# A change to a kernel

A Trainium2 kernel in Tile for eight cores. Each change is traced through the code before it is run; then its result is given, and at the end why.

## The inputs

From the reference program:

~~~python
D_MODEL = 1024
BATCH = 1
SEQ = 256
DEPTH = 2
CTX_LEN = 256
GRID_W = 64
N_DIFF_HEADS = 4
DIFF_HEAD_DIM = 64
DIFF_V_DIM = 2 * DIFF_HEAD_DIM
DIFF_WIDTH = N_DIFF_HEADS * DIFF_V_DIM
ROPE_FREQS = DIFF_HEAD_DIM // 4
ROPE_THETA = 10000.0
Q_BLOCK = 128
POOL_WINDOWS = (2, 4, 8, 16)
N_POOL_GROUPS = len(POOL_WINDOWS)
POOL_GROUP_DIM = D_MODEL // 8
POOL_WIDTH = N_POOL_GROUPS * POOL_GROUP_DIM
MIX_WIDTH = DIFF_WIDTH + POOL_WIDTH
MIX_IN_WIDTH = 3 * DIFF_WIDTH + POOL_WIDTH
CONV_WIDTH = 31
CONV_CH = D_MODEL
D_FF = 2816
N_MOD = 9
N_EVEN = (DEPTH + 1) // 2
N_ODD = DEPTH // 2
ALPHA = (2.0 * DEPTH) ** 0.25
BETA = (8.0 * DEPTH) ** -0.25
FFN_HALF = 0.5
LN_EPS = 1e-5
kernel_name = 'hybrid_diffattn_pool_conformer_dit'
_first_inputs = setup_float32
~~~

The reference program's inputs, by name, type and shape, before any split over the cores:

~~~text
x: bfloat16 [1, 256, 1024]
c: bfloat16 [1, 1024]
ctx: bfloat16 [1, 256, 1024]
c_ctx: bfloat16 [1024]
w_ada: bfloat16 [2, 1024, 9216]
b_ada: bfloat16 [2, 9216]
ln_g: bfloat16 [2, 3, 1024]
ln_b: bfloat16 [2, 3, 1024]
w_ffn_in: bfloat16 [2, 2, 1024, 5632]
w_ffn_out: bfloat16 [2, 2, 2816, 1024]
w_mix_in: bfloat16 [1, 1024, 2048]
w_mix_out: bfloat16 [1, 1024, 1024]
lam_q1: bfloat16 [1, 64]
lam_k1: bfloat16 [1, 64]
lam_q2: bfloat16 [1, 64]
lam_k2: bfloat16 [1, 64]
subln_g: bfloat16 [1, 128]
w_pool: bfloat16 [1, 4, 128, 128]
pool_scale: bfloat16 [1, 512]
w_c1: bfloat16 [1, 1024, 2048]
b_c1: bfloat16 [1, 2048]
w_dw: bfloat16 [1, 31, 1024]
b_dw: bfloat16 [1, 1024]
conv_ln_g: bfloat16 [1, 1024]
conv_ln_b: bfloat16 [1, 1024]
w_c2: bfloat16 [1, 1024, 1024]
b_c2: bfloat16 [1, 1024]
~~~

## The kernel

This version passes the check below. Parts that the changes do not touch are left out, as marked.

~~~python
import math
from contextlib import ExitStack
import ml_dtypes
import numpy as np
import concourse.bass as bass
from concourse import mybir
F32 = mybir.dt.float32
I32 = mybir.dt.int32
BF = mybir.dt.bfloat16
ALU = mybir.AluOpType
AF = mybir.ActivationFunctionType
AX = mybir.AxisListType
G8 = [list(range(8))]
ALPHA = math.sqrt(2.0)
EPS = 1e-5
LAM0 = 0.8 - 0.6
RM, RB, RC = 1594946432.0, -2.2533779, 2.28256796
def input_shard_spec():
    return {"w_ffn_out": (None, None, ("core_a", "core_b", "hbm"), None)}
def _rope_tables():
    t = np.arange(256)
    pos = np.stack([t // 64, t % 64]).astype(np.float32)
    inv = (np.float32(10000.0) ** (-np.arange(16, dtype=np.float32) / np.float32(16))).astype(np.float32)
    p = np.arange(128)
    axis, pair, f = (p // 32) % 2, (p // 16) % 2, p % 16
    ang = pos[axis] * inv[f][:, None]
    rot = np.zeros((128, 128), np.float32)
    src = np.where(pair == 0, p + 16, p - 16)
    rot[src, p] = np.where(pair == 0, -1.0, 1.0)
    return np.cos(ang).astype(np.float32), np.sin(ang).astype(np.float32), rot
def _pool_bands():
    out = np.zeros((8, 2, 128, 128), np.float32)
    for r in range(8):
        win, half = (2, 4, 8, 16)[r % 4], r // 4
        for c in range(128):
            pos = half * 128 + c
            lo, hi = max(pos - win // 2, 0), min(pos - win // 2 + win, 256)
            col = np.zeros(256, np.float32)
            col[lo:hi] = 1.0 / (hi - lo)
            col[pos] -= 1.0
            out[r, :, :, c] = col.reshape(2, 128)
    return out
def kernel(tc, ins, outs):
# ... lines 44 to 51 left out
    ET = mybir.EngineType
    with ExitStack() as es:
# ... lines 54 to 56 left out
        py = es.enter_context(tc.psum_pool(name="py", bufs=2))
        pz = es.enter_context(tc.psum_pool(name="pz", bufs=2))
        pst = es.enter_context(tc.psum_pool(name="pst", bufs=1))
        def T(shape, dt, name):
            return sb.tile(shape, dt, name=name)
        def PS(shape, dt=F32, name="mm"):
            return pm.tile(shape, dt, name=name, tag="mm")
        def bc(ap, n):
            return ap.unsqueeze(2).to_broadcast([ap.shape[0], ap.shape[1], n])
        def bk(ap, k):
            return ap.unsqueeze(1).to_broadcast([ap.shape[0], k, ap.shape[1]])
        def mrg(ap):
            return ap.rearrange("p k c t -> p k (c t)")
        V, A, PE = nc.vector, nc.scalar, nc.tensor
        m0 = T([128, 16, 2], F32, "m0")
        m1a = T([128, 24, 2], F32, "m1a")
        m1b = T([128, 32, 2], F32, "m1b")
        m2 = T([128, 72, 2], F32, "m2")
        evs = [[T([128, 9, 4, 16], BF, f"ev{i}_{h}") for h in range(2)] for i in range(4)]
        a2as = [[T([128, 8, 4, 16], BF, f"a2a{i}_{h}") for h in range(2)] for i in range(4)]
        rsr = [T([128, 8, 16], F32, f"rsr{i}") for i in range(4)]
        mixr = T([128, 8, 2, 16], BF, "mixr")
        convr = T([128, 8, 2, 16], BF, "convr")
        outr = [[T([128, 256], BF, f"outr{i}_{q}") for q in range(4)] for i in range(2)]
        cc = es.enter_context(tc.collective(
            replica_groups=G8,
            shared_outs=[t[:] for t in [m0, m1a, m1b, m2, mixr, convr] + rsr + sum(outr + evs + a2as, [])],
            sems=64))
        es.enter_context(tc.manual_schedule(engines={ET.PE, ET.SP, ET.DVE, ET.Activation, ET.Pool}))
        nsem = [0]
        def sem():
            nsem[0] += 1
            return cc.sems[nsem[0] - 1]
        def allgather(dst, src, pat):
            s = sem()
            inc = cc.remote_dma_broadcast_einops(dst, src, remote_sem=s, repeat=pat)
            cc.wait_inc(s, inc, acquire=[dst])
        def alltoall(dst, src, pat):
            s = sem()
            inc = cc.remote_dma_broadcast_einops(dst, src, remote_sem=s, rearrange=pat)
            cc.wait_inc(s, inc, acquire=[dst])
        def ek(i, k):
            return evs[i][k // 4][:, 0:8, k % 4, :]
        def ekx(i, k):
            return evs[i][k // 4][:, :, k % 4, :]
        def put_shift(i, b):
            for h in range(2):
                V.tensor_copy(out=evs[i][h][:, 8], in_=bc(b[:, 4 * h:4 * h + 4], 16))
# ... lines 105 to 118 left out
        adA = wk.tile([128, 8, 1152], BF, name="adA", tag="ada", bufs=1)
        ad0, ad1a, ad1b = adA[:, :, 0:256], adA[:, :, 256:640], adA[:, :, 640:1152]
        xcs = wk.tile([128, 2, 2, 1024], BF, name="xcs", tag="big8", bufs=1)
        xs, cs = xcs[:, 0], xcs[:, 1]
        ada, ba = ins["w_ada"], ins["b_ada"]
        def ada_src(l, off, n):
            return ada[l].rearrange("(k p) n -> p k n", p=128)[:, :, bass.ds(pid * n + off, n)]
        def dma(out, in_, after=None):
            d = nc.sync.dma_start(out=out, in_=in_)
            if after is not None:
                tc.add_manual_dep(d.ins, after.ins.name,
                                  mybir.DependencyInfo(mybir.DependencyClass.Sync, mybir.DependencyReason.DATA),
                                  reason="release this group of loads")
            return d
        dma(xs[:, 0], ins["x"][0, 0:128, :])
        for kk in range(0, 8, 4):
            dma(ad0[:, kk:kk + 4, :], ada_src(0, 0, 256)[:, kk:kk + 4])
        def ba_rows(st, r, l, off, n):
            dma(st[r:r + n, :], ba[l, bass.ds(pid * n * 128 + off, n * 128)].rearrange("(r f) -> r f", f=128))
# ... lines 138 to 140 left out
        class Ffn:
            def __init__(self, l, i):
                self.w1 = wk.tile([128, 8, 2, 352], BF, name="w1", tag="w1", bufs=3)
                self.w2 = wk.tile([128, 3, 1024], BF, name="w2", tag="w2", bufs=3)
                self.src = ins["w_ffn_in"][l, i].rearrange("(k p) (g n) -> p k g n", p=128, g=2)[:, :, :, bass.ds(pid * 352, 352)]
                self.so = ins["w_ffn_out"][l, i]
            def load1(self, kk, g, after=None):
                dma(self.w1[:, kk:kk + 4, g, :], self.src[:, kk:kk + 4, g, :], after)
            def load2(self, after=None):
                dma(self.w2[:, 0:2, :], self.so[0:256, :].rearrange("(j p) n -> p j n", p=128), after)
                dma(self.w2[0:96, 2, :], self.so[256:352, :])
            def load(self, after=None):
                for i, (kk, g) in enumerate(((0, 0), (4, 0), (0, 1), (4, 1))):
                    self.load1(kk, g, after if i == 0 else None)
                self.load2()
        W = [Ffn(0, 0)]
# ... lines 157 to 164 left out
        V.memset(junk[:], 0.0)
        def warm(n):
            ps = PS([128, 512])
            for _ in range(n):
                PE.matmul(ps[:], lhsT=junk[:, 0:128], rhs=junk[:], start=True, stop=True)
        def rsqrt(rs, v, tmp):
            y, h = tmp
            V.tensor_scalar(out=y.bitcast(I32), in0=v.bitcast(I32), scalar1=-0.5, scalar2=RM, op0=ALU.mult, op1=ALU.add)
            yield
            V.tensor_tensor(out=h, in0=y, in1=y, op=ALU.mult)
            yield
            V.tensor_tensor(out=h, in0=h, in1=v, op=ALU.mult)
            yield
            yield V.scalar_tensor_tensor(out=h, in0=h, scalar=RB, in1=h, op0=ALU.add, op1=ALU.mult)
            Norm.rs_op[0] = V.scalar_tensor_tensor(out=rs, in0=h, scalar=RC, in1=y, op0=ALU.add, op1=ALU.mult)
# ... lines 180 to 189 left out
        class ModVec:
            def __init__(self, adw, ntile, bias, dst, pool=None):
                self.adw, self.n, self.bias, self.dst = adw, ntile, bias, dst
                self.ps = (pool or pm).tile([128, ntile, 2], F32, name="mod", tag="z" if pool else "mm")
            def mm(self, lo, hi):
                for t in range(lo, hi):
                    for k in range(8):
                        PE.matmul(self.ps[:, t, :], lhsT=self.adw[:, k, t * 128:(t + 1) * 128], rhs=silc[:, :, k],
                                  start=(k == 0), stop=(k == 7))
            def send(self):
                loc = wk.tile([128, self.n, 2], F32, name="mloc", tag=f"mloc{self.n}", bufs=1)
                r = V.tensor_tensor(out=loc[:], in0=self.ps[:], in1=bc(self.bias, 2), op=ALU.add)
                allgather(self.dst[:].rearrange("p (r t) s -> p r t s", r=8), loc[:], "R p t s -> S p R t s")
                return r
        def modvec(adw, ntile, bias, dst):
            mod = ModVec(adw, ntile, bias, dst)
            mod.mm(0, ntile)
            return mod.send()
        s0 = T([128, 8, 2], F32, "s0")
        def to_T(src, a, hi=None, lo=None):
            ps = [pool.tile([128, 4, 128], BF, name="xT", tag=tag) for pool, tag in (lo or (pm, "mm"), hi or (py, "y"))]
            for k in range(8):
                PE.transpose(ps[k // 4][:, k % 4, :], src[:, a, k * 128:(k + 1) * 128], ident)
            return ps
        def mod_in(xt, s):
            hm = wk.tile([128, 8, 128], BF, name="hm", tag="hm", bufs=4)
            for k in range(4):
                V.tensor_scalar(out=hm[:, k, :], in0=xt[0][:, k, :], scalar1=s0[:, k, s:s + 1], scalar2=m0[:, k, s:s + 1],
                                op0=ALU.mult, op1=ALU.add)
            for k in range(4, 8):
                A.activation(hm[:, k, :], xt[1][:, k - 4, :], AF.Identity, bias=m0[:, k, s:s + 1], scale=s0[:, k, s:s + 1])
            return hm
        def own_resid(xt, name, hs=(0, 1), h=None):
            if h is None:
                h = T([128, 8, 16], F32, name)
            for i in hs:
                V.tensor_scalar(out=h[:, 4 * i:4 * i + 4], in0=xt[i][:, :, bass.ds(pidv * 16, 16)], scalar1=ALPHA, scalar2=None, op0=ALU.mult)
            return h
        gt = T([128, 5, 8], F32, "gt")
        def gate(idx, src_ap, mul):
            V.tensor_scalar(out=gt[:, idx, :], in0=src_ap, scalar1=mul, scalar2=None, op0=ALU.mult)
            return gt[:, idx, :]
        class Chunk:
            def __init__(self, rhs, w, recv, rs=None, shift=False):
                self.rhs, self.w, self.recv, self.rs, self.shift = rhs, w, recv, rs, shift
            def g_mm(self, j, gu, ks=range(8)):
                m = 96 if j == 2 else 128
                if j == 0 and gu == 0 and 0 in ks:
                    self.a = wk.tile([128, 3, 128], BF, name="act", tag="act")
                    self.ps = {}
                if gu == 0 and 0 in ks:
                    self.ps[j] = PS([128, 2, 144 if self.shift else 128])
                for k in ks:
                    PE.matmul(self.ps[j][0:m, gu, :], lhsT=self.w.w1[:, k, gu, j * 128:j * 128 + m], rhs=self.rhs(k),
                              start=(gu == 0 and k == 0), stop=(k == 7), skip_group_check=True)
            def silu(self, j):
                m = 96 if j == 2 else 128
                if j == 0:
                    self.sl, self.sc = {}, {}
                self.sl[j] = wk.tile([128, 128], F32, name="sl", tag="sl", bufs=3)
                if self.rs is None:
                    A.activation(self.sl[j][0:m, :], self.ps[j][0:m, 0, :], AF.Silu)
                    return
                if self.shift:
                    if j == 0:
                        self.w.bias = wk.tile([128, 3, 2], F32, name="bw", tag="bw")
                    V.tensor_copy(out=self.w.bias[0:m, j, :], in_=self.ps[j][0:m, :, 128])
                self.sc[j] = wk.tile([128, 2, 128], F32, name="sc", tag="sc", bufs=3)
                V.tensor_tensor(out=self.sc[j][0:m], in0=self.ps[j][0:m, :, 0:128], in1=bk(self.rs[0:m], 2), op=ALU.mult)
                A.activation(self.sl[j][0:m, :], self.sc[j][0:m, 0, :], AF.Silu, bias=self.w.bias[0:m, j, 0:1])
            def mul(self, j):
                m = 96 if j == 2 else 128
                if self.rs is None:
                    V.tensor_tensor(out=self.a[0:m, j, :], in0=self.sl[j][0:m, :], in1=self.ps[j][0:m, 1, :], op=ALU.mult)
                else:
                    V.scalar_tensor_tensor(out=self.a[0:m, j, :], in0=self.sc[j][0:m, 1, :], scalar=self.w.bias[0:m, j, 1:2],
                                           in1=self.sl[j][0:m, :], op0=ALU.add, op1=ALU.mult)
            def mm1x(self, j):
                for ks in (range(4), range(4, 8)):
                    for gu in range(2):
                        self.g_mm(j, gu, ks)
            def mm1(self, j, mul=True):
                self.mm1x(j)
                self.silu(j)
                if mul:
                    self.mul(j)
            def mm2(self, js, ds=range(8)):
                if 0 in js and 0 in ds:
                    self.ys = [py.tile([128, 4, 128], F32, name="y", tag="y") for _ in range(2)]
                for j in js:
                    for d in ds:
                        m = 96 if j == 2 else 128
                        self.end = PE.matmul(self.ys[d // 4][:, d % 4, :], lhsT=self.w.w2[0:m, j, d * 128:(d + 1) * 128], rhs=self.a[0:m, j, :],
                                             start=(j == 0 and d % 4 == 0), stop=(j == 2), skip_group_check=True)
            def send(self, mid=None):
                s = sem()
                inc = 0
                for hh in range(2):
                    if hh == 1 and mid is not None:
                        mid()
                    part = wk.tile([128, 8, 4, 16], BF, name="part", tag=f"part{hh}")
                    self.sent = A.copy(out=part[:], in_=self.ys[hh][:].rearrange("p k (s t) -> p s k t", s=8))
                    inc += cc.remote_dma_broadcast_einops(self.recv[hh][:], part[:], remote_sem=s, rearrange="R p S k t -> S p R k t")
                cc.wait_inc(s, inc, acquire=[t[:] for t in self.recv])
            def fold_mm(self):
                self.zt = pz.tile([128, 8, 16], F32, name="z", tag="z")
                for h in range(2):
                    for r in range(8):
                        PE.matmul(self.zt[:, 4 * h:4 * h + 4, :].rearrange("p k t -> p (k t)"), lhsT=ident,
                                  rhs=self.recv[h][:, r].rearrange("p k t -> p (k t)"), start=(r == 0), stop=(r == 7))
            def fold_vec(self, g, hres, hook=None):
                self.ln = Norm(self.zt[:], 16, g, hres, hook)
        class Norm:
            rs_op = [None]
            def __init__(self, y, n, g=None, hres=None, hook=None):
                self.n = n
                self.zbq = wk.tile([128, 8, 2, n], BF, name="zbq", tag=f"zbq{n}")
# ... lines 307 to 312 left out
                t = wk.tile([128, 8, n], F32, name="zt", tag=f"zt{n}")
                z = wk.tile([128, 8, n], F32, name="zs", tag=f"zs{n}")
# ... lines 315 to 321 left out
            def stats(self):
                n = self.n
                self.st = pst.tile([128, 2, n], F32, name="st", tag="st")
                for k in range(8):
                    PE.matmul(self.st[:].rearrange("p i t -> p (i t)"), lhsT=ones[:], rhs=self.zbq[:, k].rearrange("p i t -> p (i t)"),
                              start=(k == 0), stop=(k == 7))
            def center(self):
                n = self.n
                q = wk.tile([128, 4, n], F32, name="nq", tag=f"nq{n}", bufs=4)
                self.q = [q[:, i, :] for i in range(4)]
                self.rs = self.q[1]
                self.zc = wk.tile([128, 8, n], F32, name="zc", tag=f"zc{n}", bufs=4 if n == 16 else 1)
            def mu(self):
                V.tensor_copy(out=self.q[3], in_=self.st[:, 0, :])
            def mu2(self):
                V.tensor_tensor(out=self.q[2], in0=self.q[3], in1=self.q[3], op=ALU.mult)
            def var(self):
                V.scalar_tensor_tensor(out=self.q[0], in0=self.st[:, 1, :], scalar=EPS, in1=self.q[2], op0=ALU.add, op1=ALU.subtract)
            def sub(self):
                V.tensor_tensor(out=self.zc[:], in0=self.z, in1=bk(self.st[:, 0, :], 8), op=ALU.subtract)
            def norm(self, g, hooks=()):
                hooks = dict(hooks)
                self.last = hooks.pop(4, None)
                n = self.n
                self.center()
                self.zg = wk.tile([128, 8, n], F32, name="zg", tag=f"zg{n}", bufs=2 if n == 16 else 1)
                self.mu()
                self.sub()
                self.mu2()
                self.var()
                for i, _ in enumerate(rsqrt(self.rs, self.q[0], self.q[2:4])):
                    if i == 1:
                        V.tensor_tensor(out=self.zg[:], in0=self.zc[:], in1=bc(g, n), op=ALU.mult)
                    if i in hooks:
                        hooks[i]()
            def out(self, o, b, then=(None, None)):
                hs = (slice(0, 4), slice(4, 8))
                for h in hs:
                    V.tensor_tensor(out=self.zg[:, h], in0=self.zg[:, h], in1=bk(self.rs, 4), op=ALU.mult)
                if self.last is not None:
                    self.last()
                for h, f in zip(hs, then):
                    self.done = V.tensor_tensor(out=o[:, h], in0=self.zg[:, h], in1=bc(b[:, h], self.n), op=ALU.add)
                    if f is not None:
                        f()
            def again(self, o, g, b, eng):
                n = self.n
                eng.tensor_tensor(out=self.zc[:], in0=self.zc[:], in1=bc(g, n), op=ALU.mult)
                eng.tensor_tensor(out=self.zc[:], in0=self.zc[:], in1=bk(self.rs, 8), op=ALU.mult)
                eng.tensor_tensor(out=o, in0=self.zc[:], in1=bc(b, n), op=ALU.add)
            def send_early(self, gb, ev, rsd, hook=None):
                hm = wk.tile([128, 8, self.n], BF, name="hmo", tag=f"hmo{self.n}")
                self.center()
                gain = lambda h: V.tensor_tensor(out=hm[:, 4 * h:4 * h + 4], in0=self.zc[:, 4 * h:4 * h + 4], in1=bc(gb[0][:, 4 * h:4 * h + 4], self.n), op=ALU.mult)
                self.sub()
                self.mu()
                for h, f in enumerate((self.mu2, self.var)):
                    gain(h)
                    allgather(ev[h][:, 0:8], hm[:, 4 * h:4 * h + 4], "R p k t -> S p R k t")
                    if h == 0 and hook is not None:
                        hook()
                    f()
                for _ in rsqrt(self.rs, self.q[0], self.q[2:4]):
                    pass
                self.done = self.rs_op[0]
                return lambda: allgather(rsd[:], self.rs, "R p t -> S p R t")
            def send(self, gb, ev, hooks=()):
                hm = wk.tile([128, 8, self.n], BF, name="hmo", tag=f"hmo{self.n}")
                self.norm(gb[0][:], hooks)
                self.out(hm[:], gb[1][:], [
                    lambda h=h: allgather(ev[h][:, 0:8], hm[:, 4 * h:4 * h + 4, :], "R p k t -> S p R k t") for h in range(2)])
        nv = [0]
        def vec8():
            nv[0] += 1
            return T([128, 8], F32, f"v8_{nv[0]}")
# ... lines 397 to 400 left out
        V.tensor_copy(out=vG[:], in_=psG[:, 0:5])
        loc = modvec(ad0, 2, vG[:, 0:2], m0)
        xt.append(to_T(xs, 1, lo=(pz, "z")))
        warm(3)
        W[0].load1(0, 1, loc)
        W[0].load1(4, 1)
# ... lines 407 to 410 left out
        for kk in range(0, 8, 4):
# ... lines 412 to 436 left out
        def mod_affine(li, shift, scale):
            g, b = vec8(), vec8()
            V.scalar_tensor_tensor(out=g[:], in0=scale, scalar=1.0, in1=lng[:, li * 8:li * 8 + 8], op0=ALU.add, op1=ALU.mult)
            V.scalar_tensor_tensor(out=b[:], in0=scale, scalar=1.0, in1=lnb[:, li * 8:li * 8 + 8], op0=ALU.add, op1=ALU.mult)
            V.tensor_tensor(out=b[:], in0=b[:], in1=shift, op=ALU.add)
            return g, b
        vA = T([128, 128], F32, "vA")
        lng, lnb = vA[:, 18:66], vA[:, 66:114]
        lnA = T([128, 2, 48], F32, "lnA")
        def resid(out, ln, li, eng=V):
            ln.again(out, lnA[:, 0, li * 8:li * 8 + 8], lnA[:, 1, li * 8:li * 8 + 8], eng)
        def slot(cur, prev, g, hres, gb, ev, early=(), nwarm=0):
            for j in range(2):
                cur.mm1(j, j == 0)
                if len(early) > j:
                    early[j]()
            prev.fold_mm()
            prev.fold_vec(g() if callable(g) else g, hres, lambda: cur.mul(1))
            if xct:
                own_resid(xct.pop(), None, (1,), hc[-1])
            cur.mm1(2, False)
            prev.ln.stats()
            prev.ln.send(gb() if callable(gb) else gb, ev, {0: lambda: cur.mul(2)})
            cur.mm2((0, 1))
            cur.mm2((2,))
            cur.send()
            if nwarm:
                warm(nwarm)
        def rslot(cur, prev=None, g=None, hres=None, then=None, ln=None, stats=True):
            cur.mm1x(0)
            if ln is not None and stats:
                ln.stats()
            cur.mm1x(1)
            def silus():
                cur.silu(0)
                cur.silu(1)
            if ln is not None:
                then(ln, silus)()
            else:
                silus()
            if prev is None:
                cur.mul(0)
                cur.mm1(2, False)
                cur.mul(1)
                cur.mul(2)
                for j in range(3):
                    cur.mm2((j,))
                cur.send()
                return
            prev.fold_mm()
            prev.fold_vec(g, hres, lambda: cur.mul(0))
            cur.mul(1)
            cur.mm1x(2)
            cur.mm2((0,), range(4))
            prev.ln.stats()
            cur.silu(2)
            mid = then(prev.ln, lambda: cur.mul(2))
            cur.mm2((0,), range(4, 8))
            cur.mm2((1,))
            cur.mm2((2,))
            cur.send(mid)
        mv = {}
        vH = T([128, 13], F32, "vH")
        def mod00():
            mv["loc"] = modvec(ad1a, 3, vG[:, 2:5], m1a)
            psA = PS([128, 128], BF)
            PE.transpose(psA[:], stA[:], ident)
            V.tensor_copy(out=vA[:], in_=psA[:])
            psH = PS([128, 32], BF)
            PE.transpose(psH[:], stH[:], ident[0:32, 0:32])
            V.tensor_copy(out=vH[:], in_=psH[:, 0:13])
        def mod0():
            mv["g0l"] = gate(0, m1a[:, 0:8, 0], 0.5)
            mv["g0c"] = gate(1, m1a[:, 0:8, 1], 0.5)
        hmc, hc, xct = [], [], []
        flat = T([128, 4, 8, 128], BF, "flat")
        def flatten(ev, i):
            for h in range(2):
                V.tensor_copy(out=flat[:, i, 4 * h:4 * h + 4].rearrange("p k (r t) -> p k r t", r=8), in_=ev[h][:, 0:8].rearrange("p r k t -> p k r t"))
        def ctx_in(a, hi):
            t = to_T(cs, a, hi)
            hmc.append(mod_in(t, 1))
            hc.append(own_resid(t, f"hc{a}", (0,)))
            xct.append(t)
        h1 = T([128, 8, 2, 16], F32, "h1")
        def first():
            mod00()
            for kk in range(0, 8, 4):
                dma(ad1b[:, kk:kk + 4, :], ada_src(0, 5120, 512)[:, kk:kk + 4], mv["loc"] if kk == 0 else None)
            dma(wmi[:, :, 1, :], srcm[:, :, 1, :])
            dma(wmi[:, :, 0, :], srcm[:, :, 0, :])
            ctx_in(0, (pz, "z"))
        def gbl0():
            mv["gbl"] = mod_affine(0, m1a[:, 8:16, 0], m1a[:, 16:24, 0])
            return mv["gbl"]
# ... lines 532 to 549 left out
        ctxB = Chunk(lambda k: hmc[1][:, k, :], W[0], a2as[3])
        slot(ctxA, latB, g0l, hl[1][:], gbl, evs[1],
             early=(lambda: ctx_in(1, (pz, "z")),))
        W.append(Ffn(0, 1))
        W[1].load1(0, 0, ctxA.sent)
        for kk, gu in ((4, 0), (0, 1), (4, 1)):
            W[1].load1(kk, gu)
        modvec(ad1b, 4, vH[:, 0:4], m1b)
        slot(ctxB, ctxA, g0c, hc[0][:], gbc, evs[2])
        psB = PS([128, 64], BF)
        PE.transpose(psB[:], stB[0:64, :], ident[0:64, 0:64])
        vB = T([128, 64], F32, "vB")
        V.tensor_copy(out=vB[:], in_=psB[:])
        dwt = wk.tile([128, 31, 128], BF, name="dwt", tag="big8", bufs=1)
        def dwt_part(lo, hi):
            for t in range(lo, hi):
                nc.gpsimd.tensor_scalar(out=dwt[:, t, :], in0=ident, scalar1=vB[:, 16 + t:17 + t], scalar2=None, op0=ALU.mult)
        dwt_part(0, 9)
        wmo = wk.tile([128, 8, 1024], BF, name="wmo", tag="wsq", bufs=1)
        srco = ins["w_mix_out"][0].rearrange("(k p) n -> p k n", p=128)
        for kk in (0, 2):
            dma(wmo[:, kk:kk + 2], srco[:, kk:kk + 2], ctxB.sent if kk == 0 else None)
        def lam1(lame):
            nlam = T([128, 1], F32, "nlam")
            V.scalar_tensor_tensor(out=nlam[:], in0=lame[:, 1:2], scalar=-LAM0, in1=lame[:, 0:1], op0=ALU.add, op1=ALU.subtract)
            return nlam
        def proj(out, g, ev):
            for k in range(8):
                i = PE.matmul(out, lhsT=wmi[:, k, g, :], rhs=ek(ev, k), start=(k == 0), stop=(k == 7))
            return i
        qT = T([128, 128], BF, "qT")
# ... lines 581 to 583 left out
        psq = pz.tile([128, 2, 128], F32, name="psq", tag="z")
        rcol = T([128, 1], F32, "rcol")
        bv = T([128, 128], F32, "bv")
        def lat_k(a):
            pk = PS([128, 128])
            proj(pk[:], 1, a)
            raw = wk.tile([128, 128], BF, name="raw", tag="raw")
            A.copy(out=raw[:], in_=pk[:])
            t1 = wk.tile([128, 128], F32, name="rt1", tag="rt1")
            return raw, t1, pk
        def rope_cos(t1, pk, a):
            V.tensor_tensor(out=t1[:], in0=pk[:], in1=rope[:, 0, a * 128:(a + 1) * 128], op=ALU.mult)
        def rotate(raw):
            pr = PS([128, 128])
            PE.matmul(pr[:], lhsT=mats[:, 1, :], rhs=raw[:], start=True, stop=True)
            return pr
        def rope_sin(pr, sin):
            t2 = wk.tile([128, 128], F32, name="rt2", tag="rt2")
            V.tensor_tensor(out=t2[:], in0=pr[:], in1=sin, op=ALU.mult)
            return t2
        def rope_add(out, t1, t2):
            V.tensor_tensor(out=out, in0=t1[:], in1=t2[:], op=ALU.add)
        def lat_vu(a):
            pv = PS([128, 256])
            for k in range(8):
                i = PE.matmul(pv[:], lhsT=flat[:, a, k, :], rhs=wmi[:, k, 2:4, :].rearrange("p g n -> p (g n)"),
                              start=(k == 0), stop=(k == 7))
            A.copy(out=vs[:, a, :], in_=pv[:, 0:128])
            A.copy(out=us[:, a, :], in_=pv[:, 128:256])
            return i
        def ctx_k(a):
            pk = PS([128, 128])
            i = proj(pk[:], 1, a)
            A.copy(out=kT[:, a, :], in_=pk[:])
            return i
        def ctx_v3():
            pv = pz.tile([128, 128], F32, name="pv3", tag="z")
            for k in range(8):
                PE.matmul(pv[:], lhsT=flat[:, 3, k, :], rhs=wmi[:, k, 2, :], start=(k == 0), stop=(k == 7))
            V.scalar_tensor_tensor(out=vs[:, 3, :], in0=pv[:], scalar=rcol[:], in1=bv[:], op0=ALU.mult, op1=ALU.add)
        def ctx_k3():
            pk = PS([128, 144])
            for k in range(8):
                PE.matmul(pk[:], lhsT=wmi[:, k, 1, :], rhs=ekx(3, k), start=(k == 0), stop=(k == 7))
            bk3 = T([128, 1], F32, "bk3")
            V.tensor_copy(out=bk3[:], in_=pk[:, 128:129])
            kr = T([128, 128], F32, "kr")
            V.tensor_tensor(out=kr[:], in0=pk[:, 0:128], in1=rs3, op=ALU.mult)
            V.tensor_scalar(out=kT[:, 3, :], in0=kr[:], scalar1=bk3[:], scalar2=None, op0=ALU.add)
        def ctx_v(a):
            pv = pz.tile([128, 128], F32, name="pv2", tag="z")
            for k in range(8):
                PE.matmul(pv[:], lhsT=flat[:, a, k, :], rhs=wmi[:, k, 2, :], start=(k == 0), stop=(k == 7))
            (A.copy if a == 2 else V.tensor_copy)(out=vs[:, a, :], in_=pv[:])
        ad2 = wk.tile([128, 8, 1152], BF, name="ad2", tag="ada", bufs=1)
# ... lines 639 to 662 left out
        qraw = wk.tile([128, 128], BF, name="raw", tag="qraw")
        t1q = wk.tile([128, 128], F32, name="rt1", tag="rt1q")
        ctxB.fold_vec(g0c, hc[1][:])
        V.tensor_copy(out=qraw[:], in_=qsrc)
        V.tensor_tensor(out=t1q[:], in0=qsrc, in1=rope[:, 0, bass.ds(half * 128, 128)], op=ALU.mult)
        ctxB.ln.stats()
        A.preload_act_table_set("natural_log_exp_and_others")
        lame = T([128, 2], F32, "lame")
# ... lines 671 to 678 left out
        put_shift(3, gbc[1])
        ctxB.ln.send_early(gbc, evs[3], rsr[3])()
        rs3 = rsr[3][:].rearrange("p r t -> p (r t)")
        dwt_part(9, 22)
        for kk in (4, 6):
            dma(wmo[:, kk:kk + 2], srco[:, kk:kk + 2], ctxB.ln.done if kk == 4 else None)
        def ada2(c0, c1):
            return ada_src(1, 0, 1152)[:, :, c0:c1]
        for c0, c1 in ((0, 256), (256, 704)):
            dma(ad2[:, :, c0:c1], ada2(c0, c1))
        dma(ad2[:, 0:4, 704:1152], ada2(704, 1152)[:, 0:4])
        W.append(Ffn(1, 0))
        rope_add(qT[:], t1q, rope_sin(pr, rope[:, 1, bass.ds(half * 128, 128)]))
        sc = [py.tile([128, 4, 128], F32, name="sc", tag="y") for _ in range(2)]
        sm = T([128, 14], F32, "sm")
        pex = T([128, 2, 512], BF, "pex")
        for h in range(2):
            A.copy(out=flat[:, 3, 4 * h:4 * h + 4].rearrange("p k (r t) -> p k r t", r=8), in_=evs[3][h][:, 0:8].rearrange("p r k t -> p k r t"))
        ctx_k3()
        ctx_v(2)
# ... lines 699 to 721 left out
        po = [pz.tile([128, 128], F32, name="po", tag="z") for _ in range(2)]
# ... lines 723 to 744 left out
        on = T([128, 128], BF, "on")
        V.tensor_scalar(out=on[:], in0=o1[:], scalar1=rr[:, 2:3], scalar2=1.0 - LAM0, op0=ALU.mult, op1=ALU.mult)
        pot = PS([128, 128], BF)
        PE.transpose(pot[:], on[:], ident)
        mk = V.tensor_scalar(out=mixs[:, :, 0, :], in0=pot[:].rearrange("p (s t) -> p s t", s=8),
                        scalar1=vA[:, 122:123], scalar2=None, op0=ALU.mult)
        alltoall(mixr[:], mixs[:], "R p S c t -> S p R c t")
        W[1].load2(mk)
        dma(ad2[:, 4:8, 704:1152], ada2(704, 1152)[:, 4:8])
        gb = mod_affine(1, m1b[:, 8:16, 0], m1b[:, 16:24, 0])
        g2 = gate(2, m1b[:, 24:32, 0], 0.5)
        put_shift(0, gb[1])
        mod2 = ModVec(ad2, 9, vH[:, 4:13], m2, pz)
        mod2.mm(0, 5)
        dwt_part(22, 31)
        def square_mm(w, rhs, g5, hres, gb, pair, nwarm):
            lns = []
            def mm(out, r, ds):
                for d in ds:
                    for k in range(8):
                        PE.matmul(out[:, d, :], lhsT=w[:, k, d * 128:(d + 1) * 128], rhs=r(k), start=(k == 0), stop=(k == 7))
            def norm(a, ps):
                lns.append(Norm(ps, 16, g5, hres[:, :, a, :]))
            def send(a):
                (nwarm[a] if callable(nwarm[a]) else lambda: warm(nwarm[a]))()
                lns[a].send_early(gb, evs[pair + a], rsr[pair + a])()
            if rhs(0, None) is not None:
                ps = pz.tile([128, 8, 32], F32, name="ysq", tag="z")
                mm(ps, lambda k: rhs(k, None), range(8))
                warm(3)
                for a in range(2):
                    norm(a, ps[:, :, 16 * a:16 * a + 16])
                lns[0].stats()
                send(0)
                lns[1].stats()
                mod2.mm(5, 9)
            else:
                pss = [pz.tile([128, 8, n], F32, name="ysq", tag="z") for n in (16, 32)]
                mm(pss[0], lambda k: rhs(k, 0), range(8))
                mm(pss[1], lambda k: rhs(k, 2), range(6))
                norm(0, pss[0][:])
                lns[0].stats()
                mm(pss[1], lambda k: rhs(k, 2), range(6, 8))
                send(0)
                norm(1, pss[1][:, :, 16:32])
            return lns
        mixv = mixr[:].rearrange("p (c h) x t -> p h x c t", c=2)
        h2 = T([128, 8, 2, 16], F32, "h2")
        for i in range(2):
            V.tensor_scalar(out=lnA[:, i, :], in0=vA[:, 18 + 48 * i:66 + 48 * i], scalar1=ALPHA, scalar2=None, op0=ALU.mult)
        for a, c in enumerate((latA, latB)):
            resid(h1[:, :, a, :], c.ln, 0)
        lnm = square_mm(wmo, lambda k, a: mixv[:, k % 4, k // 4], m1b[:, 0:8, 0], h1, gb, 0, (3,))
        def chunks(w, pair, recv):
            return [Chunk(lambda k, a=a: (ek if a else ekx)(pair + a, k), w, a2as[recv + a], rsr[pair + a][:].rearrange("p r t -> p (r t)"), a == 0)
                    for a in range(2)]
        def early(gb, i):
            return lambda ln, hook: ln.send_early(gb, evs[i], rsr[i], hook)
        f2 = chunks(W[1], 0, 0)
        f3 = chunks(W[2], 2, 2)
        def f2a(ln, hook):
            r = early(gb, 1)(ln, hook)
            mod2.send()
            return r
        rslot(f2[0], then=f2a, ln=lnm[1], stats=False)
        W[2].load1(0, 0, lnm[1].done)
        W[2].load1(4, 0)
        for a in range(2):
            resid(h2[:, :, a, :], lnm[a], 1)
        gb2 = mod_affine(2, m2[:, 0:8, 0], m2[:, 8:16, 0])
        put_shift(2, gb2[1])
        W[2].load1(0, 1, f2[0].sent)
        W[2].load1(4, 1)
        h3 = T([128, 8, 2, 16], F32, "h3")
        rslot(f2[1], f2[0], g2, h2[:, :, 0, :], early(gb2, 2))
        W[2].load2(f2[1].sent)
        resid(h3[:, :, 0, :], f2[0].ln, 2)
        wc1 = T([128, 8, 2, 128], BF, "wc1")
        srcc = ins["w_c1"][0].rearrange("(k p) (g n) -> p k g n", p=128, g=2)[:, :, :, bass.ds(pid * 128, 128)]
        wc2 = wk.tile([128, 8, 1024], BF, name="wc2", tag="wsq", bufs=1)
        srcw = ins["w_c2"][0].rearrange("(k p) n -> p k n", p=128)
        g3 = gate(3, m2[:, 16:24, 0], 0.5)
        gb3 = mod_affine(3, m2[:, 24:32, 0], m2[:, 32:40, 0])
        put_shift(0, gb3[1])
        rslot(f3[0], f2[1], g2, h2[:, :, 1, :], early(gb2, 3))
        for g in range(2):
            dma(wc1[:, :, g, :], srcc[:, :, g, :], f3[0].sent if g == 0 else None)
# ... lines 832 to 836 left out
        for kk in (0, 2):
# ... lines 838 to 843 left out
        def glu_mm(a):
# ... lines 845 to 853 left out
            sc = wk.tile([128, 2, 128], F32, name="sc", tag="sc", bufs=3)
            rs = rsr[a][:].rearrange("p r t -> p (r t)")
            V.tensor_tensor(out=sc[:, 1, :], in0=pa[:, 1, 0:128], in1=rs, op=ALU.mult)
            sg = wk.tile([128, 128], F32, name="sg", tag="sg")
# ... lines 858 to 861 left out
        def glu(a, sc, sg):
            V.scalar_tensor_tensor(out=zp[:, 15 + a * 128:143 + a * 128], in0=sg[:], scalar=1.0, in1=sc[:, 0, :], op0=ALU.add, op1=ALU.mult)
        def dwconv(pc, lo, hi, taps):
            for t in taps:
                PE.matmul(pc[:, 0:hi - lo], lhsT=dwt[:, t, :], rhs=zp[:, t + lo:t + hi], start=(t == taps[0]), stop=(t == taps[-1]))
# ... lines 867 to 875 left out
        for kk in (4, 6):
            dma(wc2[:, kk:kk + 2], srcw[:, kk:kk + 2], f3[1].ln.done if kk == 4 else None)
        pc = py.tile([128, 144], F32, name="pc", tag="y")
# ... lines 879 to 883 left out
        pc = py.tile([128, 144], F32, name="pc", tag="y")
# ... lines 885 to 896 left out
        mk = V.tensor_tensor(out=zcv[:, :, 1, :], in0=pc[:, 16:144].rearrange("p (s t) -> p s t", t=16),
                             in1=acc[0][:, 16:144].rearrange("p (s t) -> p s t", t=16), op=ALU.add)
        alltoall(convr[:], zcv[:], "R p S c t -> S p R c t")
        W[3].load(mk)
        GP = nc.gpsimd
# ... lines 902 to 904 left out
        h4b = T([128, 8, 2, 16], F32, "h4b")
# ... lines 906 to 910 left out
        cst = pst.tile([128, 2, 32], F32, name="cst", tag="st")
# ... lines 912 to 918 left out
        def csub(a):
            V.tensor_tensor(out=cz[a][:], in0=convr[:, :, a, :], in1=bk(cst[:, 0, 16 * a:16 * a + 16], 8), op=ALU.subtract)
        def cmul(a):
            V.tensor_tensor(out=cz[a][:], in0=cz[a][:], in1=bc(vB[:, 0:8], 16), op=ALU.mult)
        csub(0)
        V.tensor_tensor(out=cn[:, 2, :], in0=cn[:, 3, :], in1=cn[:, 3, :], op=ALU.mult)
        V.scalar_tensor_tensor(out=cn[:, 0, :], in0=cst[:, 1, :], scalar=EPS, in1=cn[:, 2, :], op0=ALU.add, op1=ALU.subtract)
        for i, _ in enumerate(rsqrt(cn[:, 1, :], cn[:, 0, :], (cn[:, 2, :], cn[:, 3, :]))):
            (lambda: cmul(0), lambda: None, lambda: None, lambda: None)[i]()
        cact = T([128, 2, 8, 16], BF, "cact")
        for a in range(2):
            V.tensor_tensor(out=cz[a][:], in0=cz[a][:], in1=bk(cn[:, 1, 16 * a:16 * a + 16], 8), op=ALU.mult)
            V.tensor_tensor(out=cz[a][:], in0=cz[a][:], in1=bc(vB[:, 8:16], 16), op=ALU.add)
            A.activation(cact[:, a], cz[a][:], AF.Silu)
            if a == 0:
                csub(1)
                cmul(1)
        gb = mod_affine(4, m2[:, 48:56, 0], m2[:, 56:64, 0])
        g4 = gate(4, m2[:, 64:72, 0], 0.5)
        put_shift(2, gb[1])
        h5 = T([128, 8, 2, 16], F32, "h5")
        lnc = square_mm(wc2, lambda k, a: None if a is None else cact[:, a, k, :] if a < 2 else cact[:, :, k, :], m2[:, 40:48, 0], h4b, gb, 2, (0,))
        f4 = chunks(W[3], 2, 0)
        brow = T([64, 256], BF, "brow")
        for q in range(4):
# ... lines 944 to 946 left out
        def finish(ln):
            fin = wk.tile([128, 2, 4, 16], BF, name="fin", tag="fin")
            sc = wk.tile([64, 32], F32, name="fsc", tag="fsc")
            col = wk.tile([64, 1], F32, name="fcol", tag="fcol")
            ln.center()
            ln.mu()
            ln.sub()
            ln.mu2()
            gain = lambda i: V.tensor_tensor(out=fin[:, i], in0=ln.zc[:].rearrange("p (q i) t -> p i q t", i=2)[:, i],
                                             in1=bc(lng[:, 40:48].rearrange("p (q i) -> p i q", i=2)[:, i], 16), op=ALU.mult)
            gain(0)
            ln.var()
            gain(1)
            steps = rsqrt(None, ln.q[0], ln.q[2:4])
            next(steps)
            next(steps)
            V.tensor_tensor(out=sc[:, 0:16], in0=ln.q[2][0:64, :], in1=diag[:], op=ALU.mult)
            next(steps)
            next(steps)
            V.scalar_tensor_tensor(out=sc[:, 16:32], in0=ln.q[3][0:64, :], scalar=RC, in1=sc[:, 0:16], op0=ALU.add, op1=ALU.mult, accum_out=col[:])
            return fin, col
        def emit(fc, a):
            fin, col = fc
            fsb = wk.tile([64, 256], BF, name="fsb", tag="fsb")
            pf = PS([64, 2, 128], BF)
            for i in range(2):
                PE.transpose(pf[:, i, :], fin[:, i].rearrange("p q t -> p (q t)"), ident)
            V.scalar_tensor_tensor(out=fsb[:], in0=pf[:].rearrange("p i f -> p (i f)"), scalar=col[:], in1=brow[:], op0=ALU.mult, op1=ALU.add)
            for q in range(4):
                allgather(outr[a][q][:], fsb[16 * q:16 * q + 16, :], "R p c -> S (R p) c")
            for q in range(4):
                nc.sync.dma_start(out=outs[0][0, a * 128:(a + 1) * 128, 256 * q:256 * q + 256], in_=outr[a][q][:])
        rslot(f4[0], then=early(gb, 3), ln=lnc[1])
        for a in range(2):
            resid(h5[:, :, a, :], lnc[a], 4)
        fins = []
        def final(ln, hook):
            hook()
            fins.append(finish(ln))
        rslot(f4[1], f4[0], g4, h5[:, :, 0, :], final)
        fin0, = fins
# ... lines 988 to 993 left out
~~~

## The check

Each version is built for the chip and then run in the instruction-level simulator with its race detector on. The run must end, and the outputs must be finite and agree with the reference within bounds. A version can fail by a data race, a semaphore race, a deadlock, NaN or inf, wrong values, a read of memory that it has not written, or a refusal by the build. The simulator fills memory that was never written with NaN and refuses most reads of bytes that still belong to an earlier tile. Tile gives a tile its slot at its first write; tiles of one tag take their slots in the order in which the code first writes them, while other ready work may be reordered; a deadlock over slots is found when the kernel is built. The race detector takes semaphore waits and drains, with what follows from them, as order. Queue order serves between TensorE's matmuls and transposes, except in the row-tile case below; on another engine it does not order a compute instruction's write after an earlier compute instruction's read, whatever the distance. It also counts as data races, when nothing orders them, two engines on one PSUM bank and 32-partition quadrant, reads included; two matmuls from different row tiles of one tiling mode into one bank and quadrant; and two Pool instructions in which different Q7 cores both read or both write the same 16 partitions, the cores being counted from each operand's start partition. A wait on an engine's compute instruction covers its earlier compute instructions. Most reads of SBUF or PSUM bytes last written under another tensor's name are refused, padding included.

## Change 1, to the kernel above

~~~diff
--- before.py
+++ after.py
@@ -77,10 +77,10 @@
         rsr = [T([128, 8, 16], F32, f"rsr{i}") for i in range(4)]
         mixr = T([128, 8, 2, 16], BF, "mixr")
         convr = T([128, 8, 2, 16], BF, "convr")
-        outr = [[T([128, 256], BF, f"outr{i}_{q}") for q in range(4)] for i in range(2)]
+        outr = [T([128, 4, 256], BF, f"outr{i}") for i in range(2)]
         cc = es.enter_context(tc.collective(
             replica_groups=G8,
-            shared_outs=[t[:] for t in [m0, m1a, m1b, m2, mixr, convr] + rsr + sum(outr + evs + a2as, [])],
+            shared_outs=[t[:] for t in [m0, m1a, m1b, m2, mixr, convr] + rsr + outr + sum(evs + a2as, [])],
             sems=64))
         es.enter_context(tc.manual_schedule(engines={ET.PE, ET.SP, ET.DVE, ET.Activation, ET.Pool}))
         nsem = [0]
@@ -369,20 +369,23 @@
                 eng.tensor_tensor(out=self.zc[:], in0=self.zc[:], in1=bc(g, n), op=ALU.mult)
                 eng.tensor_tensor(out=self.zc[:], in0=self.zc[:], in1=bk(self.rs, 8), op=ALU.mult)
                 eng.tensor_tensor(out=o, in0=self.zc[:], in1=bc(b, n), op=ALU.add)
-            def send_early(self, gb, ev, rsd, hook=None):
+            def send_early(self, gb, ev, rsd, hooks=()):
+                hooks = dict(hooks)
+                run = lambda k: hooks[k]() if k in hooks else None
                 hm = wk.tile([128, 8, self.n], BF, name="hmo", tag=f"hmo{self.n}")
                 self.center()
                 gain = lambda h: V.tensor_tensor(out=hm[:, 4 * h:4 * h + 4], in0=self.zc[:, 4 * h:4 * h + 4], in1=bc(gb[0][:, 4 * h:4 * h + 4], self.n), op=ALU.mult)
                 self.sub()
                 self.mu()
                 for h, f in enumerate((self.mu2, self.var)):
-                    gain(h)
+                    self.sent = gain(h)
                     allgather(ev[h][:, 0:8], hm[:, 4 * h:4 * h + 4], "R p k t -> S p R k t")
-                    if h == 0 and hook is not None:
-                        hook()
+                    if h == 0:
+                        run("z")
                     f()
-                for _ in rsqrt(self.rs, self.q[0], self.q[2:4]):
-                    pass
+                run("g")
+                for i, _ in enumerate(rsqrt(self.rs, self.q[0], self.q[2:4])):
+                    run(i)
                 self.done = self.rs_op[0]
                 return lambda: allgather(rsd[:], self.rs, "R p t -> S p R t")
             def send(self, gb, ev, hooks=()):
@@ -467,22 +470,20 @@
             if ln is not None and stats:
                 ln.stats()
             cur.mm1x(1)
-            def silus():
+            def first():
                 cur.silu(0)
                 cur.silu(1)
+                cur.mul(0)
+                cur.mul(1)
             if ln is not None:
-                then(ln, silus)()
-            else:
-                silus()
-            if prev is None:
-                cur.mul(0)
-                cur.mm1(2, False)
-                cur.mul(1)
-                cur.mul(2)
+                cur.mm1x(2)
+                then(ln, {"g": first, 0: lambda: cur.silu(2), 3: lambda: cur.mul(2)})()
                 for j in range(3):
                     cur.mm2((j,))
                 cur.send()
                 return
+            cur.silu(0)
+            cur.silu(1)
             prev.fold_mm()
             prev.fold_vec(g, hres, lambda: cur.mul(0))
             cur.mul(1)
@@ -490,7 +491,7 @@
             cur.mm2((0,), range(4))
             prev.ln.stats()
             cur.silu(2)
-            mid = then(prev.ln, lambda: cur.mul(2))
+            mid = then(prev.ln, {"z": lambda: cur.mul(2)})
             cur.mm2((0,), range(4, 8))
             cur.mm2((1,))
             cur.mm2((2,))
@@ -567,8 +568,8 @@
         dwt_part(0, 9)
         wmo = wk.tile([128, 8, 1024], BF, name="wmo", tag="wsq", bufs=1)
         srco = ins["w_mix_out"][0].rearrange("(k p) n -> p k n", p=128)
-        for kk in (0, 2):
-            dma(wmo[:, kk:kk + 2], srco[:, kk:kk + 2], ctxB.sent if kk == 0 else None)
+        for k0, k1 in ((0, 2), (2, 4), (4, 5)):
+            dma(wmo[:, k0:k1], srco[:, k0:k1], ctxB.sent if k0 == 0 else None)
         def lam1(lame):
             nlam = T([128, 1], F32, "nlam")
             V.scalar_tensor_tensor(out=nlam[:], in0=lame[:, 1:2], scalar=-LAM0, in1=lame[:, 0:1], op0=ALU.add, op1=ALU.subtract)
@@ -680,13 +681,11 @@
         ctxB.ln.send_early(gbc, evs[3], rsr[3])()
         rs3 = rsr[3][:].rearrange("p r t -> p (r t)")
         dwt_part(9, 22)
-        for kk in (4, 6):
-            dma(wmo[:, kk:kk + 2], srco[:, kk:kk + 2], ctxB.ln.done if kk == 4 else None)
+        dma(wmo[:, 5:8], srco[:, 5:8], ctxB.ln.done)
         def ada2(c0, c1):
             return ada_src(1, 0, 1152)[:, :, c0:c1]
         for c0, c1 in ((0, 256), (256, 704)):
             dma(ad2[:, :, c0:c1], ada2(c0, c1))
-        dma(ad2[:, 0:4, 704:1152], ada2(704, 1152)[:, 0:4])
         W.append(Ffn(1, 0))
         rope_add(qT[:], t1q, rope_sin(pr, rope[:, 1, bass.ds(half * 128, 128)]))
         sc = [py.tile([128, 4, 128], F32, name="sc", tag="y") for _ in range(2)]
@@ -749,8 +748,7 @@
         mk = V.tensor_scalar(out=mixs[:, :, 0, :], in0=pot[:].rearrange("p (s t) -> p s t", s=8),
                         scalar1=vA[:, 122:123], scalar2=None, op0=ALU.mult)
         alltoall(mixr[:], mixs[:], "R p S c t -> S p R c t")
-        W[1].load2(mk)
-        dma(ad2[:, 4:8, 704:1152], ada2(704, 1152)[:, 4:8])
+        dma(ad2[:, :, 704:1152], ada2(704, 1152), mk)
         gb = mod_affine(1, m1b[:, 8:16, 0], m1b[:, 16:24, 0])
         g2 = gate(2, m1b[:, 24:32, 0], 0.5)
         put_shift(0, gb[1])
@@ -776,8 +774,10 @@
                     norm(a, ps[:, :, 16 * a:16 * a + 16])
                 lns[0].stats()
                 send(0)
+                mod2.mm(5, 9)
+                warm(1)
                 lns[1].stats()
-                mod2.mm(5, 9)
+                warm(1)
             else:
                 pss = [pz.tile([128, 8, n], F32, name="ysq", tag="z") for n in (16, 32)]
                 mm(pss[0], lambda k: rhs(k, 0), range(8))
@@ -794,21 +794,22 @@
             V.tensor_scalar(out=lnA[:, i, :], in0=vA[:, 18 + 48 * i:66 + 48 * i], scalar1=ALPHA, scalar2=None, op0=ALU.mult)
         for a, c in enumerate((latA, latB)):
             resid(h1[:, :, a, :], c.ln, 0)
-        lnm = square_mm(wmo, lambda k, a: mixv[:, k % 4, k // 4], m1b[:, 0:8, 0], h1, gb, 0, (3,))
+        lnm = square_mm(wmo, lambda k, a: mixv[:, k % 4, k // 4], m1b[:, 0:8, 0], h1, gb, 0, (0,))
         def chunks(w, pair, recv):
             return [Chunk(lambda k, a=a: (ek if a else ekx)(pair + a, k), w, a2as[recv + a], rsr[pair + a][:].rearrange("p r t -> p (r t)"), a == 0)
                     for a in range(2)]
         def early(gb, i):
-            return lambda ln, hook: ln.send_early(gb, evs[i], rsr[i], hook)
+            return lambda ln, hooks: ln.send_early(gb, evs[i], rsr[i], hooks)
         f2 = chunks(W[1], 0, 0)
         f3 = chunks(W[2], 2, 2)
-        def f2a(ln, hook):
-            r = early(gb, 1)(ln, hook)
+        def f2a(ln, hooks):
+            r = early(gb, 1)(ln, hooks)
+            W[1].load2(ln.sent)
+            W[2].load1(0, 0)
+            W[2].load1(4, 0)
             mod2.send()
             return r
         rslot(f2[0], then=f2a, ln=lnm[1], stats=False)
-        W[2].load1(0, 0, lnm[1].done)
-        W[2].load1(4, 0)
         for a in range(2):
             resid(h2[:, :, a, :], lnm[a], 1)
         gb2 = mod_affine(2, m2[:, 0:8, 0], m2[:, 8:16, 0])
@@ -937,7 +938,7 @@
         g4 = gate(4, m2[:, 64:72, 0], 0.5)
         put_shift(2, gb[1])
         h5 = T([128, 8, 2, 16], F32, "h5")
-        lnc = square_mm(wc2, lambda k, a: None if a is None else cact[:, a, k, :] if a < 2 else cact[:, :, k, :], m2[:, 40:48, 0], h4b, gb, 2, (0,))
+        lnc = square_mm(wc2, lambda k, a: None if a is None else cact[:, a, k, :] if a < 2 else cact[:, :, k, :], m2[:, 40:48, 0], h4b, gb, 2, (2,))
         f4 = chunks(W[3], 2, 0)
         brow = T([64, 256], BF, "brow")
         for q in range(4):
@@ -973,15 +974,15 @@
                 PE.transpose(pf[:, i, :], fin[:, i].rearrange("p q t -> p (q t)"), ident)
             V.scalar_tensor_tensor(out=fsb[:], in0=pf[:].rearrange("p i f -> p (i f)"), scalar=col[:], in1=brow[:], op0=ALU.mult, op1=ALU.add)
             for q in range(4):
-                allgather(outr[a][q][:], fsb[16 * q:16 * q + 16, :], "R p c -> S (R p) c")
-            for q in range(4):
-                nc.sync.dma_start(out=outs[0][0, a * 128:(a + 1) * 128, 256 * q:256 * q + 256], in_=outr[a][q][:])
+                allgather(outr[a][:, q, :], fsb[16 * q:16 * q + 16, :], "R p c -> S (R p) c")
+            for eng, q in ((nc.sync, 0), (nc.scalar, 2)):
+                eng.dma_start(out=outs[0][0, a * 128:(a + 1) * 128, 256 * q:256 * q + 512], in_=outr[a][:, q:q + 2, :].rearrange("p q c -> p (q c)"))
         rslot(f4[0], then=early(gb, 3), ln=lnc[1])
         for a in range(2):
             resid(h5[:, :, a, :], lnc[a], 4)
         fins = []
         def final(ln, hook):
-            hook()
+            hook["z"]()
             fins.append(finish(ln))
         rslot(f4[1], f4[0], g4, h5[:, :, 0, :], final)
         fin0, = fins
~~~

### Trace

1. Hunks in order.
 - `outr`: eight `[128,256]` BF tiles become two `[128,4,256]` tiles, and the `shared_outs` list is edited to match.
 - `send_early`: `hook` becomes a `hooks` dict with keys "z", "g", 0..3; `self.sent` is new.
 - `rslot`: the `ln` branch runs `mm1x(2)` before the norm, with silu/mul as hooks; the `prev` branch passes `{"z": ...}`.
 - `wmo` loads are split 0:2, 2:4, 4:5, 5:8.
 - The `ad2` columns 704:1152 become one load, after `mk`; `W[1].load2` and `W[2].load1` move into `f2a`.
 - `square_mm`: `mod2.mm(5, 9)` moves before `lns[1].stats()`, and `warm` counts change (tag "mm").
 - `lnc` warm count becomes 2.
 - `emit`: slices of `outr[a]`, two output DMAs, one of them on `nc.scalar`.
 - `final` calls `hook["z"]()`.

2. `outr` and its list. The old `sum(outr + evs + a2as, [])` flattened lists of lists. The new `rsr + outr + sum(evs + a2as, [])` has `outr` as a flat list of tiles, so `t[:]` applies to each. Bytes per partition: 8·512 = 4096 before, 2·2048 = 4096 after. Space does not grow here.

3. `emit` indices. `outr[a][:, q, :]` is `[128,256]`, the shape the pattern "R p c -> S (R p) c" needs: R=8 blocks of p=16 rows, from `fsb[16*q:16*q+16]`. Row R·16+p of slice q is written by core R. Are four allgathers into one tile still disjoint? q=0 covers columns 0..255, q=3 covers 768..1023; yes. Each has its own `sem()`, and `acquire=[dst]` names a slice, as `ev[h][:, 0:8]` already does. The output DMA for q=0 reads `[:, 0:2]` flattened to 512 columns into output columns 0:512; q=2 reads 2:4 into 512:1024. All 1024 columns are covered once. Each DMA needs two acquires (q, q+1), both stated in the first loop before either DMA. The flattened step is 256 elements between q, so "p (q c)" merges legally.

4. DMA on the Scalar queue. The Trainium skill's DMA page says DMAs from SP and ACT are both hardware-generated, and plain copies are allowed there. Could the ACT queue stall on a wait that its own later work must feed? The allgather of `outr[0]` depends on `finish`, a PE transpose and a DVE op, all before it in the code. Every core runs the same order, so a peer's contribution needs nothing from this core's later ACT work. No cycle follows. Lines 988 to 993, which call `emit`, are left out; they are unchanged.

5. `send_early` callers. `ctxB.ln.send_early(gbc, evs[3], rsr[3])()` and `send(a)` pass no hooks, so `dict(())` is empty and `run` returns None. `early` forwards the dict. Key trip: `rsqrt` yields four times, i = 0,1,2,3; key 3 runs after the fourth yield, before the last op that writes `rs`. Hook ops touch only chunk tiles, not `self.q[2]`, `q[3]`, so they cannot disturb the iteration. `self.done = self.rs_op[0]` is still read after the loop ends. The stretch holding `f3[1]`'s norm is partly left out; whether a call there passes a bare callable cannot be seen.

6. `rslot` with `ln`. For `f2[0]`: PE runs `mm1x(0)`, `mm1x(1)`, `mm1x(2)`. Are three "mm" tiles live at once a problem? Each is 2·144·4 = 1152 bytes, one bank. The pools `py`, `pz`, `pst` take 2+2+1 of 8 banks; `pm`'s depth is in left-out lines 54 to 56. With three slots j=2 takes a slot last used by a `warm` tile, which only PE touches.
 With two slots, j=2 would wait for `silu(0)`'s DVE reads of `ps[0]`. Those wait for PE's earlier `mm1x(0)` and DVE's earlier norm ops, whose `stats` precede `mm1x(2)` on PE (in `square_mm`, or before `mm1x(1)`). Per-engine order gives no cycle either way.

7. Order inside the hooks. "g" runs silu(0), silu(1), mul(0), mul(1); key 0 runs silu(2); key 3 runs mul(2). `bias` is allocated at j=0 and column j is written at silu(j) before mul(j) reads it. Tags "sl" and "sc" have three buffers, one per j. `self.a` is allocated in `g_mm`, first written at mul(0), and read by `mm2((j,))` only after `then(...)()` returns. All of j=0,1,2 are written by then, with 96 rows at j=2 on both sides.

8. Does DVE block on something its own delayed sends must supply? At "g", `silu(0)` needs `rsr[0]` and `evs[0]` from all cores. These are the sends of `lns[0]`, which every core issues in `square_mm` before `rslot`. What is delayed is `rsr[1]`, needed only by `f2[1]`, and `m2`, first needed by `gb2` after `rslot`. For `f4[0]` the pair is `rsr[2]`/`evs[2]` from `lnc[0]`, and `rsr[3]` is the delayed one. No cross-core cycle.

9. Which readers could a remote write now overtake? `f2[0]`'s late reads of `rsr[0]` feed `sc`, `a`, `mm2`, then its alltoall; the next writer of `rsr[0]`/`evs[0]` comes after folds that need those alltoalls from all cores. The later `silu(2)` still sits before that send, so the chain orders it.

10. The `prev` branch: old code also called both silus before `fold_mm` when `ln` was None; the two straight lines repeat that. "z" runs at h==0, where the old hook ran. `final` receives exactly `{"z": ...}` because `f4[1]` has `prev` and no `ln`. The printed calls with `ln` have no `prev`, so the early return loses nothing.

11. Loads. `wmo`: 0:2, 2:4, 4:5, 5:8 cover k=0..7; `ctxB.ln.done` is set before its use. `ad2`: 0:256, 256:704, 704:1152 cover all 1152. `mod2.mm(0,5)` reads columns 0:640, loaded already; t=5..8 reads 640:1152, written by the load after `mk`, earlier in the code. `W[1].load2(ln.sent)`: `self.sent` is the second `gain`, an instruction like `done`. `W[1].w2` is first written there and first read by `f2[0].mm2`, later in the code. The order of "w2" first writes stays W[0], W[1], W[2].

12. SP order. SP holds `ad2` (waits for `mk`), then `W[1].load2` (waits for `gain(1)` of `lnm[1]`). `gain(1)` needs `lns[1].stats`, now behind `mod2.mm(5,9)`, which needs the `ad2` load ahead of it on SP. The chain runs forward only. `W[2].load1(0,0)` loses its explicit wait but writes a third "w1" buffer (`bufs=3`), with no earlier tenant among W[0], W[1].

13. PSUM in `square_mm`. `st` has one buffer: `lns[1].stats` waits for `lns[0]`'s reads, issued on DVE in `send(0)` before anything that needs later PE work. `mod2.ps` and `ysq` hold the two "z" slots as before; the next "z" tile, in `fold_mm` of `f2[0]`, comes after `mod2.send` reads `mod2.ps`. `start` at each t clears only bits; finished columns keep their data by the PSUM page. `warm` writes only its own "mm" tile and reads `junk`, which is memset. `warm(0)` writes nothing, so it takes no slot.

14. Weighing. No fault was found on the printed lines. The riskiest new access is the two-slice read of `outr[a][:, q:q+2, :]` from the Scalar queue; the acquires `cc.wait_inc(s, inc, acquire=[dst])` for both slices close it. Remaining doubt lies in the left-out `pm` depth and the unseen `f3[1]` lines. The forecast is a pass.

Verdict before the run: it passes the check (chance of passing: 86 in 100).

### Result

The version passed the check.

## Why change 1 passed

A near version read memory that it had not written, or went out of bounds:

~~~text
concourse.bass_interp.WorkerFailure: Worker process crashed during simulation: 1 (exit code 1), 2 (exit code 1), 3 (exit code 1), 7 (exit code 1), 8 (exit code 1)
Worker 1 raised RuntimeError: Attempt to read data for sbuf tensor w2_798 (id: 108) accessed memory that's uninitialized
(The other workers' errors are in this exception's `raised`, and on stderr.)
~~~

From that version to this one:

~~~diff
--- before.py
+++ after.py
@@ -805,10 +805,10 @@
         def f2a(ln, hooks):
             r = early(gb, 1)(ln, hooks)
+            W[1].load2(ln.sent)
+            W[2].load1(0, 0)
+            W[2].load1(4, 0)
             mod2.send()
             return r
         rslot(f2[0], then=f2a, ln=lnm[1], stats=False)
-        W[1].load2(lnm[1].sent)
-        W[2].load1(0, 0)
-        W[2].load1(4, 0)
         for a in range(2):
             resid(h2[:, :, a, :], lnm[a], 1)
~~~

The easiest break was the second FFN weight load. This version drops `W[1].load2(mk)`, so `W[1].w2` must be filled elsewhere before `cur.mm2((j,))` of `f2[0]`, which `rslot` reaches right after `then(ln, {...})()`. The load now stands inside `f2a`, which is that `then`, so `W[1].load2(ln.sent)` precedes the matmul reads in the code and Tile makes them wait for the DMA.

The near version put `W[1].load2(lnm[1].sent)` after `rslot(f2[0], then=f2a, ...)`. All of `mm2` for `f2[0]` was then traced before any write of that tile. Its run stopped with `w2_798` "uninitialized". The message names the tensor but not the instruction, and the only `w2` load that the two versions place differently is that of `W[1].w2`. `W[0]`'s load could not help, since tag `w2` has three buffers and the tile is another one.

The deciding rule comes from the code and the check: dependencies follow the traced order, and a read traced ahead of its first write has no write to wait for. The two `W[2].load1` calls were safe in either place, because `f3[0]` reads them much later.

On a chip. No chip run of this version is shown, and a pass in the simulator leaves that open.

The trace in hindsight. The forecast was right. Step 11 decided it: "first written there and first read by `f2[0].mm2`, later in the code" is the exact property that the near version lacks. Step 12 adds that the SP order and the `ln.sent` wait run forward only. Step 11 has one false detail: of the columns 640:1152 that t=5..8 read, the load after `mk` writes only 704:1152, and 640:704 come from the earlier load of 256:704. Both loads stand before the reads in the code, so its conclusion holds. The result shows that the open doubts of step 6 (depth of `pm`, left out), step 5 (the unseen `f3[1]` caller) and step 4 (the left-out `emit` calls) did no harm, though it does not show those lines. Steps 4, 5 and 6 rested partly on those unprinted lines.

To carry over. When a load is moved into or past a helper that takes a callback, find the first traced read of the loaded tile inside that helper and check that the load is traced before it, not merely near it.
